# A change to a kernel

A Trainium2 kernel in Tile. Each change is traced through the code before it is run; then its result is given, and at the end why.

## The inputs

From the reference program:

~~~python
D_MODEL = 1024
BATCH = 1
SEQ = 256
DEPTH = 2
HEAD_DIM = 64
EPS = 1e-6
SWA_Q_HEADS = 8
SWA_KV_HEADS = 2
SWA_GROUP = SWA_Q_HEADS // SWA_KV_HEADS
WINDOW = 128
BLOCK = 128
SWA_WIDTH = SWA_Q_HEADS * HEAD_DIM
KV_WIDTH = SWA_KV_HEADS * HEAD_DIM
SSM_WIDTH = D_MODEL // 2
SSM_GROUP_CH = 16
SSM_GROUPS = SSM_WIDTH // SSM_GROUP_CH
SSM_STATE = 64
DT_MIN = 0.001
DT_MAX = 0.1
EVEN_IN = SWA_WIDTH + 2 * KV_WIDTH + SSM_WIDTH
EVEN_MIX = SWA_WIDTH + SSM_WIDTH
SB_HEADS = D_MODEL // HEAD_DIM
SB_WIDTH = SB_HEADS * HEAD_DIM
SB_BLOCK = 128
D_FF = -(-8 * D_MODEL // (3 * 256)) * 256
N_EVEN = (DEPTH + 1) // 2
N_ODD = DEPTH // 2
DEPTH_2 = 1
GLA_HEADS = 4
GLA_DK = 64
GLA_DV = 128
GLA_LOWRANK = 16
GLA_TAU = 16.0
GLA_CHUNK = 64
MOBA_HEADS = 8
MOBA_DH = 64
MOBA_BLOCK = 256
MOBA_TOPK = 3
MOBA_QCHUNK = 128
REL_BUCKETS = 32
REL_MAX_DIST = 128
MEM_LEN = 256
MEM_HEADS = 4
MEM_DH = 128
N_GROUPS = 4
EXPERTS_PER_GROUP = 8
N_EXPERTS = N_GROUPS * EXPERTS_PER_GROUP
def setup_inputs(seed=0):
    out = dict(first_inputs(seed))
    for name, value in second_inputs(seed + 1).items():
        if name != "x":
            out[name + "_2"] = value
    return out
def setup_inputs(seed=0):
    import zlib
    import numpy as np
    out = dict(_drawn_inputs(seed))
    spreads = {}
    factors = {'even_norm': 3.682,
     'q_norm': 5.761,
     'k_norm': 8.0,
     'sinks': 4.31,
     'ssm_a_re': 56.502,
     'ssm_c_im': 2.692,
     'ssm_b_glu': 8.0,
     'odd_norm': 2.729,
     'g_mem_2': 8.0,
     'g_mix_2': 3.109,
     'b_alpha_2': 3.601,
     'g_gla_head_2': 3.69,
     'g_cross_2': 8.0,
     'b_router_group_2': 28.896,
     'b_router_expert_2': 57.288,
     'g_final_2': 8.057,
     'g_moe_2': 8.0,
     'w_router_group_2': 2.77,
     'w_router_expert_2': 2.835}
    for name, (base, spread) in spreads.items():
        noise = np.random.default_rng([zlib.crc32(name.encode()), seed]).standard_normal(out[name].shape)
        drawn = base * np.exp(spread * noise) if base else spread * noise
        out[name] = __import__('jax').numpy.asarray(drawn.astype(out[name].dtype))
    for name, factor in factors.items():
        out[name] = (out[name] * factor).astype(out[name].dtype)
    return out
~~~

## The kernel

This version passes the check below. Parts that the changes do not touch are left out, as marked.

~~~python
import math
from contextlib import ExitStack
import numpy as np
import concourse.bass as bass
import concourse.tile as tile
from concourse import mybir
F32 = mybir.dt.float32
F32R = mybir.dt.float32r
BF16 = mybir.dt.bfloat16
I32 = mybir.dt.int32
AF = mybir.ActivationFunctionType
OP = mybir.AluOpType
AX = mybir.AxisListType
PSUM = bass.MemoryType.PSUM
P = 128
S = 256
D = 1024
# ... lines 18 to 24 stand in the diff
def bias_onehot():
    i = np.arange(512)
    dist = i - 127
    n = np.maximum(dist, 0)
    nf = np.maximum(n, 1).astype(np.float32)
    large = 16 + (np.log(nf / np.float32(16)) / np.float32(math.log(8.0))
                  * np.float32(16)).astype(np.int32)
# ... lines 32 to 37 left out
class K:
# ... lines 39 to 42 left out
    def pool(self, name, bufs=1, ctx=None, **kw):
# ... lines 44 to 52 left out
    def ps(self, name="ps"):
        return self.psum.tile([P, 512], F32, tag="ps", name=name)
# ... lines 55 to 59 left out
    def mm(self, out, lhsT, rhs, start, stop, **kw):
        self.lastmm = self.nc.tensor.matmul(out, lhsT, rhs, start=start, stop=stop, **kw).ins
# ... lines 62 to 66 left out
    def warm(self, ps, n):
        for _ in range(n):
            self.mm(ps[:, 0:P], self.ones, self.ones, True, True)
    def load(self, src):
        n1, n2 = src.shape[1], src.shape[2]
        w = self.wtile(n1, n2)
        with self.after(*self.queue):
            ins = self.nc.sync.dma_start(w, src).ins
# ... lines 75 to 77 left out
    def wtile(self, n1, n2):
        self.nw += 1
        return self.wrot[self.nw % len(self.wrot)]().rearrange("p (a b) -> p a b", a=n1)
    def grow(self, name, nw, nh, nt, ctx=None):
        ctx = ctx or self.ctx
        keep = self.wrot, self.hrot, self.trot
        def back():
            self.wrot, self.hrot, self.trot = keep
        ctx.callback(back)
# ... lines 87 to 94 left out
    def base(self):
        ctx = ExitStack()
        keep = self.wrot, self.hrot, self.nw, self.nh
        def back():
            self.wrot, self.hrot, self.nw, self.nh = keep
        ctx.callback(back)
        self.wrot, self.hrot, self.nw, self.nh = self.wbase, self.hbase, -1, -1
        return ctx
    def pre_next(self):
        if self.nexts:
            next(self.nexts.pop(0))
# ... lines 106 to 110 left out
    def split(self, w):
        n1, n2 = w.shape[1], w.shape[2]
        self.nh += 1
        t = self.hrot[self.nh % len(self.hrot)]().rearrange("p (c a b) -> p c a b", c=2, a=n1)
        h, l = t[:, 0], t[:, 1]
        with self.after(*self.hold):
            self.last = self.put_split(h, l, w, self.low)
# ... lines 118 to 132 left out
    def put_split(self, h, l, src, eng=None):
        return (self.nc.scalar.activation(h, src, AF.Copy).ins,
                (eng or self.nc.vector).tensor_tensor(l, src, h.bitcast(F32), op=OP.subtract).ins)
    def rsqrt(self, y, v, scale, pool, v2=None):
        V = self.nc.vector
        shp = list(v.shape)
# ... lines 139 to 141 left out
        if v2 is not None:
            V.tensor_scalar(x, v, v2, EPS, op0=OP.add, op1=OP.add)
        else:
            V.tensor_scalar(x, v, scale, EPS, op0=OP.mult, op1=OP.add)
        yi = y.bitcast(I32)
        V.tensor_scalar(yi, x.bitcast(I32), 1, None, op0=OP.arith_shift_right)
        V.tensor_scalar(xh, x, -0.5, None, op0=OP.mult)
        V.tensor_scalar(yi, yi, -1, 0x5F3759DF, op0=OP.mult, op1=OP.add)
        for _ in range(3):
# ... lines 151 to 156 left out
    def bcast_row(self, src, n):
        return bass.AP(tensor=src.tensor, offset=src.offset, ap=[[0, P], [1, n]])
    def gain(self, src, q=None):
        g = self.gpool.tile([P, D], F32, tag="gain", name="gain")
        (q or self.nc.gpsimd).dma_start(g, self.bcast_row(src, D))
        return g
    def inv_rms(self, xt):
        ss = self.small.tile([P, 2], F32, tag="ss", name="ss")
        for c in range(2):
            junk = self.junkp.tile([P, 512], BF16, tag="junk", name="junk")
            self.nc.scalar.activation(junk, xt[:, c * 512:(c + 1) * 512], AF.Square, scale=1.0 / 32,
# ... lines 168 to 171 left out
    def xT_pair(self, name):
        return (self.xpool.tile([P, 8, S], F32R, tag="xTh", name=name + "h"),
                self.xpool.tile([P, 8, S], F32R, tag="xTl", name=name + "l"))
    def gemm_ws(self, out, wp, xp, nk=8, f=0, ks=None, first=True, M=P):
        fs = slice(f * P, f * P + M)
        for k in ks or range(nk):
            self.mm3(out, (wp[0][:, k, fs], wp[1][:, k, fs]), (xp[0][:, k], xp[1][:, k]),
                     first and k == 0, k == nk - 1, skip_group_check=ks is not None)
    def gemm_ts(self, ps, halves, xp, cs=(0, 1)):
        for c in cs:
            wp = halves[c]
            for t in range(2):
                tk = slice(t * P, (t + 1) * P)
                for k in range(4):
                    kk = 4 * c + k
                    xh, xl = xp[0][:, kk, tk], xp[1][:, kk, tk]
                    o = ps[:, t * 256:(t + 1) * 256]
                    first = kk == 0 and t == 0
                    self.mm(o, xh, wp[0][:, k], first, False, skip_group_check=True)
                    self.mm(o, xh, wp[1][:, k], False, False, skip_group_check=True)
                    self.mm(o, xl, wp[0][:, k], False, kk == 7, skip_group_check=True)
    def ffn(self, x, i):
        nc, a = self.nc, self.a
        V = nc.vector
        wg, wu, wd = a["ffn_w_gate"][i], a["ffn_w_up"][i], a["ffn_w_down"][i]
        n = DFF // 256
        def gate_up(j):
            ld = [self.load_cols(w, j * 256) for w in (wg, wu)]
# ... lines 200 to 205 left out
        with ExitStack() as ctx:
# ... lines 207 to 209 left out
            hq = [[] for _ in range(n)]
            def down(j):
                return hq[j], self.wrows(wd, j * 256)
            for j in range(n):
                wp = gate_up(j) if j else w0
                ps = [self.ps("gu") for _ in range(2)]
                for ks in ((range(4), range(4, 8)) if j == 0 else (range(8),)):
                    for f in range(2):
                        for c in range(2):
                            self.gemm_ws(ps[f][:, c * S:(c + 1) * S], wp[f][c], xp, ks=ks, first=c == 0)
                            if j + f + c + ks[0] == 0:
                                nrm.part(1, 1)
                if j == 0:
                    r, R = nrm.both()
                    Rb = R[:, None].to_broadcast([P, 2, S])
# ... lines 225 to 233 left out
                if 0 < j < n - 1:
                    piece = down(j - 1)
# ... lines 236 to 238 left out
            late = [down(n - 2), down(n - 1)]
            self.finish(x, acc, late, False)
    def ktiles(self, m):
        return [(m[0][:, k], m[1][:, k]) for k in range(m[0].shape[1])]
# ... lines 243 to 245 left out
    def accumulate(self, acc, pieces, t, first, last, cs=(0, 1)):
        ts = slice(t * P, (t + 1) * P)
        k = [(lhs[f], wp[f]) for lhs, wp in pieces for f in range(len(lhs))]
        for c in cs:
            cols = slice(c * 512, (c + 1) * 512)
            for i, ((lh, ll), (wh, wl)) in enumerate(k):
                self.mm3(acc[t][c], (lh[:, ts], ll[:, ts]), (wh[:, 0, cols], wl[:, 0, cols]),
                         first and i == 0, last and i == len(k) - 1)
    def out_proj(self, x, pieces, mp, skew=1, hooks=(), acc=None):
# ... lines 255 to 286 left out
    def even(self, x):
# ... lines 288 to 306 left out
        for f in range(2):
            cs = slice(f * P, (f + 1) * P)
# ... lines 309 to 323 left out
        tw, order = [], []
        for c in range(2):
# ... lines 326 to 328 left out
            if c == 0:
                with self.after(*self.hold):
                    tw.append(self.split(tu[0][:, :, 0:P]))
                order = self.last
# ... lines 333 to 342 left out
        after = self.last[0]
# ... lines 344 to 432 left out
        def pieces(j):
            self.low = nc.gpsimd if j < 2 else None
            if j == 1:
                self.hold = [mixed]
            if j >= 2:
                return self.wrows(wo, j * 256)
            wt = self.wtile(2, D)
            for gq in range(2):
                src = bass.AP(tensor=wo.tensor, offset=wo.offset + (gq * 256 + j * 64) * D,
                              ap=[[D, 64], [128 * D, 2], [1, D]])
                nc.sync.dma_start(wt[64 * gq:64 * gq + 64], src)
            return [self.split(wt[:, f:f + 1]) for f in range(2)]
# ... lines 445 to 453 left out
        for sq, hs in ((qT, slice(0, 8)), (junk, slice(8, 10))):
# ... lines 455 to 496 left out
        self.last = self.put_split(mix[:, 0, :, ts], mix[:, 1, :, ts], o.rearrange("p (k n) -> p k n", k=4))
    def parity(self, nh):
        return list(range(0, nh, 2)) + list(range(1, nh, 2))
    def soft_exp(self, pool, s, nh, nk, score, bias, scale, sink8, rq=None):
        nc = self.nc
        order = self.parity(nh)
# ... lines 503 to 505 left out
        src = []
# ... lines 507 to 539 left out
    def transpose_p(self, pool, dst, s, den, nh, nk, diag=False):
# ... lines 541 to 547 left out
        for c in range(0, nh if not diag else 0, 4):
            hs = slice(c, c + 4)
# ... lines 550 to 561 left out
    def odd(self, x):
        nc, a = self.nc, self.a
        V = nc.vector
# ... lines 565 to 584 left out
        for c in (0, 2, 4, 5):
            cs = slice(c * P, (c + 1) * P)
# ... lines 587 to 600 left out
        for j in range(4):
# ... lines 602 to 604 left out
            for t in range(2):
                nc.scalar.activation(v[:, t, j * 256:(j + 1) * 256], pvs[j][:, t * 256:(t + 1) * 256], AF.Copy,
                                     scale=r[:, t:t + 1])
# ... lines 608 to 649 left out
    def stick(self, pp, q, k, v, mix, i):
        nc = self.nc
        V = nc.vector
# ... lines 653 to 662 left out
        nc.scalar.activation(e, e, AF.Exp, scale=-1.0)
        nc.scalar.activation(e, e, AF.Ln, bias=1.0)
        V.scalar_tensor_tensor(sp, zv, 0.0, e, op0=OP.max, op1=OP.add)
        for cs, n in ((slice(512, 768), P), (slice(0, 512), S)):
# ... lines 667 to 680 left out
        ps = z0
        for par in range(2):
            pr = slice(64 * par, 64 * par + 64)
            hs = slice((2 * i + par) * 64, (2 * i + par) * 64 + 64)
# ... lines 685 to 688 left out
    def bias_table(self, tp, ctx):
        nc = self.nc
        bias = tp.tile([P, 8, 256], F32, name="bias")
        oh = self.b8("oh")
        val, oh = oh[0:8, 512:1024], oh[0:33, 0:512]
# ... lines 694 to 699 left out
        ps = self.pa("bt")
# ... lines 701 to 707 left out
    def mixer(self, x):
        nc, a = self.nc, self.a
        V, G = nc.vector, nc.gpsimd
# ... lines 711 to 718 left out
        mp = self.pool("mix", 1, ctx)
# ... lines 720 to 742 left out
        for j in range(2):
            for t in range(2):
                nc.scalar.activation(rg[:, t, j * 256:(j + 1) * 256], pr[j][:, t * 256:(t + 1) * 256], AF.Silu,
                                     scale=r[:, t:t + 1])
# ... lines 747 to 767 left out
        for j in range(2):
            ps = self.ps("gv")
            ts(ps, 512 + j * 256)
            for t in range(2):
                nc.scalar.activation(vg[:, t, j * 256:(j + 1) * 256], ps[:, t * 256:(t + 1) * 256], AF.Copy,
                                     scale=r[:, t:t + 1])
# ... lines 774 to 777 left out
        ps = self.ps("alr")
# ... lines 779 to 783 left out
        ps = self.ps("la")
# ... lines 785 to 795 left out
        V.scalar_tensor_tensor(la, la, 0.0, d1, op0=OP.min, op1=OP.subtract)
        V.tensor_tensor_scan(cum, self.seg, la, 0.0, op0=OP.mult, op1=OP.add)
# ... lines 798 to 805 left out
        nc.scalar.activation(e2, d1, AF.Exp, scale=-1.0 / 16)
        nc.scalar.activation(e1, d1, AF.Exp, scale=1.0 / 16)
        nc.scalar.activation(e3, d2, AF.Exp, scale=-1.0 / 16)
        nc.scalar.activation(e4, cum, AF.Exp, scale=1.0 / 16)
        qb = self.b8("gqk").rearrange("p (i n) -> p i n", i=4)
        q, qs, ks, kl = [qb[:, i] for i in range(4)]
        V.scalar_tensor_tensor(two(q), two(psk[0]), 0.125, Rb, op0=OP.mult, op1=OP.mult)
        V.tensor_tensor(two(kr), two(psk[1]), Rb, op=OP.mult)
        V.tensor_tensor(ks, kr, e2, op=OP.mult)
        V.tensor_tensor(qs, q, e1, op=OP.mult)
        V.tensor_tensor(kl, kr, e3, op=OP.mult)
        V.tensor_tensor(q, q, e4, op=OP.mult)
# ... lines 818 to 831 left out
        for j in range(2):
            ps = self.ps("mv")
            ts(ps, 2576 + j * 256)
            for t in range(2):
                nc.scalar.activation(vm[:, t, j * 256:(j + 1) * 256], ps[:, t * 256:(t + 1) * 256], AF.Copy,
                                     scale=r[:, t:t + 1])
# ... lines 838 to 855 left out
        mg = [self.b8("merged", F32R).rearrange("p (k n) -> p k n", k=8) for _ in range(2)]
        wpj = [a["w_proj_gla_2"][0], a["w_proj_moba_2"][0]]
        for j in range(2):
            tw = [self.load(wpj[c][:, j * 512:(j + 1) * 512].rearrange("(k p) n -> p k n", p=P))
                  for c in range(2)]
            for f in range(4):
# ... lines 862 to 865 left out
                for c, o in enumerate((og, om)):
# ... lines 867 to 888 left out
        ps = self.pa("mo")
# ... lines 890 to 896 left out
    def gla(self, mp, qe, qs, ks, kl, vg, rg, e4, og):
        nc = self.nc
        V = nc.vector
# ... lines 900 to 902 left out
        for par in range(2):
# ... lines 904 to 906 left out
            for t in range(2):
                for f in range(2):
                    for n in range(2):
                        sl = tok(t, f, n)
                        self.mm(pv[64 * n:64 * n + 64, t, f], ks[pr, sl], qs[pr, sl], True, True)
            am = mp.tile([P, 4, 64], F32, name=f"att{par}")
            V.tensor_tensor(am, ps[:, 0:256].rearrange("p (m c) -> p m c", c=64),
                            self.causal64[:, None, :].to_broadcast([P, 4, 64]), op=OP.mult)
            att.append(am.rearrange("p (t f) c -> p t f c", t=2))
        ps = self.pa("klT")
        for t in range(2):
            for f in range(2):
                nc.tensor.transpose(ps[:, (2 * t + f) * P:(2 * t + f + 1) * P],
                                    kl[:, f * S + t * P:f * S + (t + 1) * P], self.ident)
        klt = mp.tile([P, 2, 2, P], F32)
        nc.scalar.activation(klt, ps.rearrange("p (t f n) -> p t f n", t=2, f=2), AF.Copy)
        yield
        pk = [self.pa("kv0"), self.pa("kv1")]
        for n in range(3):
            t, cp = divmod(n, 2)
            cr = slice(64 * cp, 64 * cp + 64)
            for f in range(2):
                for par in range(2):
                    h = 2 * f + par
                    self.mm(pk[cp][64 * par:64 * par + 64, t * 256 + f * P:t * 256 + (f + 1) * P],
                            klt[cr, t, f, 64 * par:64 * par + 64], vg[cr, t, h * P:(h + 1) * P], True, True)
        st = mp.tile([P, 768], F32, tag="st", name="st").rearrange("p (n f v) -> p n f v", n=3, f=2)
        nc.scalar.activation(st[:, 0], pk[0][:, 0:256].rearrange("p (f n) -> p f n", f=2), AF.Copy)
        for n in (1, 2):
            t, cp = divmod(n, 2)
            for f in range(2):
                last = f * S + n * 64 + 63
                V.scalar_tensor_tensor(st[:, n, f], st[:, n - 1, f], e4[:, last:last + 1],
                                       pk[cp][:, t * 256 + f * P:t * 256 + (f + 1) * P],
# ... lines 941 to 944 left out
        for t in range(2):
# ... lines 946 to 951 left out
            nc.scalar.activation(os_[:, t], ps, AF.Copy)
        for par in range(2):
# ... lines 954 to 956 left out
            for n in (1, 2, 3):
                t, cp = divmod(n, 2)
                for f in range(2):
                    self.mm(pv[64 * cp:64 * cp + 64, t, f], qe[pr, f * S + n * 64:f * S + n * 64 + 64],
# ... lines 961 to 971 left out
        for t in range(2):
            hs = slice(4 * t, 4 * t + 4)
            V.tensor_tensor(s4[:, hs], o4[:, hs], rs[:, hs, None].to_broadcast([P, 4, P]), op=OP.mult)
            nc.gpsimd.tensor_tensor(sq[:, t], sq[:, t], rg[:, t], op=OP.mult)
        yield
        for t in range(2):
            ps = self.pa("ogT")
            for i in range(4):
                nc.tensor.transpose(ps[:, i * P:(i + 1) * P], sq[:, t, i * P:(i + 1) * P], self.ident)
# ... lines 981 to 983 left out
    def mem_norm(self):
        nc, a = self.nc, self.a
        self.memctx = ExitStack()
        self.early = [self.pool("e0", 1, side="right")]
        mem = self.early[0].tile([P, 2048], F32, tag="w", name="mem").rearrange("p (t n) -> p t n", t=2)
# ... lines 989 to 994 left out
        nc.gpsimd.tensor_tensor(mem, mem, mn.g[:, None].to_broadcast([P, 2, D]), op=OP.mult)
        yield
        self.early.append(self.pool("e1", 1, side="right"))
# ... lines 998 to 1000 left out
        mn.part(0, 0)
        yield
        mn.part(0, 1)
        mn.part(1, 0)
        yield
        mn.part(1, 1)
        self.mem_n = mT, r, mn.spread(r)
        yield
    def mem(self, x):
        nc, a = self.nc, self.a
        V = nc.vector
# ... lines 1012 to 1022 left out
        self.grow("ch", 0, 4, 0, ctx)
        mp = self.pool("mem", 1, ctx)
# ... lines 1025 to 1029 left out
        lv = [bp().rearrange("p (k n) -> p k n", k=8) for _ in range(2)]
# ... lines 1031 to 1036 left out
        def keys(j):
            ps = self.ps("ck")
            for f in range(2):
                self.gemm_ws(ps[:, f * S:(f + 1) * S], w0[j][f], mT)
                if j + f == 0:
                    nrm.part(1, 1)
            V.tensor_tensor(k[:, 2 * j:2 * j + 2], ps.rearrange("p (t n) -> p t n", t=2),
                            Rm[:, None].to_broadcast([P, 2, S]), op=OP.mult)
        keys(0)
        wp = [[self.split(w[:, :, f * P:(f + 1) * P]) for f in range(2)] for w in lq]
        pq = [self.ps("cq") for _ in range(2)]
# ... lines 1048 to 1051 left out
        for j in range(2):
            V.tensor_tensor(qT[:, 2 * j:2 * j + 2], pq[j].rearrange("p (t n) -> p t n", t=2),
                            R[:, None].to_broadcast([P, 2, S]), op=OP.mult)
# ... lines 1055 to 1057 left out
        for j in range(2):
# ... lines 1059 to 1063 left out
            for t in range(2):
                nc.scalar.activation(v[:, t, j * 256:(j + 1) * 256], ps[:, t * 256:(t + 1) * 256], AF.Copy,
                                     scale=rm[:, t:t + 1])
# ... lines 1067 to 1074 left out
    def cross(self, pool, b, t, qT, k, v, om):
# ... lines 1076 to 1080 left out
        pT = self.transpose_p(pool, b[:, 1024:], att, den, 4, S)
        yield
        ps = self.pa("co")
        for i, h in enumerate(self.parity(4)):
            for b in range(2):
                self.mm(ps[:, h * P:(h + 1) * P], v[:, b, h * P:(h + 1) * P], pT[:, b, i], b == 0, b == 1)
        self.put_split(om[:, 0, :, ts], om[:, 1, :, ts], ps.rearrange("p (k n) -> p k n", k=4))
# ... lines 1088 to 1098 stand in the diff
        o = pool.tile([P, 2, n], F32, name=name)
        V.tensor_tensor_scan(c.rearrange("p t n -> p (t n)"), seg[:, 0:2 * n], ge.rearrange("p t n -> p (t n)"), 0.0,
                             op0=OP.mult, op1=OP.add)
        V.scalar_tensor_tensor(o, c, 1.0, ge, op0=OP.is_equal, op1=OP.mult)
        return o
    def route(self, pool, lg, seg4, seg8):
        nc = self.nc
        V = nc.vector
# ... lines 1107 to 1111 left out
        def over(m, n):
            return m[..., None].to_broadcast(list(m.shape) + [n])
        m1, m2, gm = t2("m1", 4), t2("m2", 4), t2("gm")
        e32, ge, em = t2("e32", 32), t2("ge", 4), t2("em", 32)
        V.tensor_reduce(m1, groups(el), axis=AX.X, op=OP.max)
        V.tensor_reduce(gm, gl, axis=AX.X, op=OP.max)
        V.tensor_tensor(groups(e32), groups(el), over(m1, 8), op=OP.is_ge)
        V.tensor_tensor(ge, gl, over(gm, 4), op=OP.is_ge)
# ... lines 1120 to 1122 left out
        V.tensor_reduce(m2, groups(em), axis=AX.X, op=OP.max)
        V.tensor_tensor(groups(o1), groups(o1), over(og, 8), op=OP.mult)
        V.tensor_tensor(groups(e32), groups(em), over(m2, 8), op=OP.is_ge)
        o2 = self.first_of(pool, e32, seg8, 32, "o2")
        V.tensor_tensor(groups(o2), groups(o2), over(og, 8), op=OP.mult)
        A, Wt = pool.tile([P, 2, 32], BF16, name="A"), t2("Wt", 32)
        V.tensor_tensor(A, o1, o2, op=OP.add)
# ... lines 1130 to 1136 left out
        V.tensor_tensor(p2, m2, m1, op=OP.subtract)
        nc.scalar.activation(p2, p2, AF.Exp)
        V.tensor_scalar(d, p2, 1.0, None, op0=OP.add)
        V.reciprocal(d, d)
        V.tensor_tensor(d, d, over(gs, 4), op=OP.mult)
        V.tensor_tensor(p2, d, p2, op=OP.mult)
        V.tensor_tensor(groups(Wt), groups(o1), over(d, 8), op=OP.mult)
        V.tensor_tensor(groups(o2), groups(o2), over(p2, 8), op=OP.mult)
        V.tensor_tensor(Wt, Wt, o2, op=OP.add)
        yield Wt
    def moe(self, x):
        nc, a = self.nc, self.a
        V = nc.vector
        wg, wu, wd = (a[n][0] for n in ("w_exp_gate_2", "w_exp_up_2", "w_exp_down_2"))
        xT = self.xpool.tile([P, 8, S], F32, tag="xTh", name="rT")
# ... lines 1152 to 1155 left out
        ctx = ExitStack()
        b = self.wbase[0]
        self.queue = [self.lastdma]
        def w1(i):
            pool = self.pool(f"moew{i}", 1, ctx)
            return lambda: pool.tile([P, 2048], F32, tag="w", name="w")
        mw = [w1(i) for i in range(9)]
# ... lines 1163 to 1170 stand in the diff
        seg4 = mp.tile([P, 8], F32)
        seg8 = mp.tile([P, 64], F32)
        for q, n in ((seg4, 4), (seg8, 8)):
            nc.gpsimd.memset(q, 1.0)
            nc.gpsimd.memset(q.rearrange("p (m n) -> p m n", n=n)[:, :, 0:1], 0.0)
        lg = mp.tile([P, 2, 36], F32, name="lg")
        pl = [self.ps("rt") for _ in range(2)]
        for t in range(2):
            if t:
                nrm.part(1, 1)
# ... lines 1181 to 1190 left out
        A = next(routes)
        ps = self.ps("rk")
        self.mm(ps[:, 0:64], self.before, A.rearrange("p t n -> p (t n)"), True, False)
        self.mm(ps[:, 32:64], self.ones16, A[:, 0], False, True)
        with self.after(self.lastmm):
            self.warm(warm, 5)
        rk = mp.tile([P, 2, 32], F32, name="rk")
# ... lines 1198 to 1210 stand in the diff
            for c in range(2):
                for k0 in range(4 * c, 4 * c + 4, n):
# ... lines 1213 to 1229 stand in the diff
            ot = mp.tile([P, 2, P], F32, tag="ot", name="ot")
# ... lines 1231 to 1268 stand in the diff
                xe = next(nxt)
                next(nxt)
# ... lines 1271 to 1297 stand in the diff
        self.spill(x, xo, nrm, r, rk, A, Wt, mp, gf, o)
        ctx.close()
    def final_gain(self):
        nc = self.nc
        w = self.wtile(2, D)
        row = self.a["g_final_2"]
        nc.sync.dma_start(w[0:1, 1], row.rearrange("(o n) -> o n", o=1))
        for c in range(2):
            cs = slice(c * 512, (c + 1) * 512)
            ps = self.ps("gf")
            self.mm(ps, self.ones[0:1], w[0:1, 1, cs], True, True)
            nc.scalar.activation(w[:, 0, cs], ps, AF.Copy)
        return w[:, 0]
    def final(self, x, g, o, fin, t, c):
        nc = self.nc
        V = nc.vector
        xs, gs, os_ = [[v[:, t, k * 512:(k + 1) * 512] if v is not g else v[:, k * 512:(k + 1) * 512]
# ... lines 1315 to 1320 left out
        V.scalar_tensor_tensor(os_[1], xs[1], r, gs[1], op0=OP.mult, op1=OP.mult)
        nc.scalar.activation(os_[0], os_[0], AF.Copy, scale=r)
        for k in range(2):
            nc.sync.dma_start(self.out[0, t * P:(t + 1) * P, k * 512:(k + 1) * 512], os_[k])
    def spill(self, x, xo, nrm, r, rk, A, Wt, mp, gf, o):
        nc, a, tc = self.nc, self.a, self.tc
        V = nc.vector
        ps = self.ps("cnt")
# ... lines 1329 to 1335 left out
        wg, wu, wd = (a[n][0] for n in ("w_exp_gate_2", "w_exp_up_2", "w_exp_down_2"))
        with tc.If(most > CAP):
            with tc.tile_pool(name="spd", bufs=1, space=bass.MemoryType.DRAM) as dp:
                dw = dp.tile([P, 2, 32], F32, name="dw")
                wv = mp.tile([P, 2, 32], F32, name="wv")
                V.scalar_tensor_tensor(wv, rk, float(CAP), Wt, op0=OP.is_gt, op1=OP.mult)
                nc.sync.dma_start(dw, wv)
                R = nrm.spread(r)
                xT = self.wtile(8, S)
                for t in range(2):
                    for c in range(2):
                        ps = self.ps("spT")
                        for i in range(4):
                            k = 4 * c + i
                            nc.tensor.transpose(ps[:, i * P:(i + 1) * P], x[:, t, k * P:(k + 1) * P], self.ident)
                        ks = slice(4 * c, 4 * c + 4)
                        V.tensor_tensor(xT[:, ks, t * P:(t + 1) * P], ps.rearrange("p (k n) -> p k n", k=4),
                                        self.gcol[:, ks, None].to_broadcast([P, 4, P]), op=OP.mult)
                hT = self.wtile(8, S)
                hT, up = hT[:, 0:4], hT[:, 4]
                cg = [self.wtile(4, 512) for _ in range(2)]
                cd = [self.wtile(2, D) for _ in range(2)]
                with tc.For_i(0, 32) as e:
                    we = mp.tile([P, 2, 1], F32, name="we")
                    nc.sync.dma_start(we, dw[:, :, bass.ds(e, 1)])
                    for i, w in enumerate((wg, wu)):
# ... lines 1362 to 1364 left out
                        for f in range(4):
# ... lines 1366 to 1369 left out
                            if i == 0:
                                V.tensor_tensor(hT[:, f], ps[:, 0:S], R, op=OP.mult)
                                nc.scalar.activation(hT[:, f], hT[:, f], AF.Silu)
                            else:
                                V.tensor_tensor(up, ps[:, 0:S], R, op=OP.mult)
                                V.tensor_tensor(hT[:, f], hT[:, f], up, op=OP.mult)
                    for c in range(2):
                        nc.sync.dma_start(cd[c], wd[bass.ds(e, 1), c * 256:(c + 1) * 256, :]
                                          .rearrange("o (k p) n -> p (o k) n", p=P))
                    for t in range(2):
                        for c in range(2):
                            y = self.ps("spy")
                            for f in range(4):
                                self.mm(y, hT[:, f, t * P:(t + 1) * P],
                                        cd[f // 2][:, f % 2, c * 512:(c + 1) * 512], f == 0, f == 3)
                            xs = xo[:, t, c * 512:(c + 1) * 512]
                            V.scalar_tensor_tensor(xs, y, we[:, t], xs, op0=OP.mult, op1=OP.add)
                fin = Norm(self, xo, None, None, (), pool=mp)
                for t in range(2):
                    for c in range(2):
                        self.final(xo, gf, o, fin, t, c)
# ... lines 1391 to 1393 left out
    def consts(self):
        nc = self.nc
        cp = self.cpool
        self.ones = cp.tile([P, P], F32, name="ones")
        nc.vector.memset(self.ones, 1.0)
        self.ident = cp.tile([P, P], F32, name="ident")
        nc.gpsimd.memset(self.ident, 1.0)
        self.made = nc.gpsimd.affine_select(out=self.ident, in_=self.ident, pattern=[[-1, P]],
                                            compare_op=OP.is_equal, fill=0.0, base=0, channel_multiplier=1).ins
    def late_consts(self):
        nc = self.nc
        cp = self.pool("late", side="right")
        self.ones16 = cp.tile([P, P], BF16, name="ones16")
        nc.gpsimd.memset(self.ones16, 1.0)
        self.before = cp.tile([P, P], BF16, name="before")
        nc.gpsimd.memset(self.before, 1.0)
        nc.gpsimd.affine_select(out=self.before, in_=self.before, pattern=[[1, P]], compare_op=OP.is_gt,
                                fill=0.0, base=0, channel_multiplier=-1)
        a = self.a
        self.wr = cp.tile([P, 8, 36], F32, name="wr")
        nc.gpsimd.dma_start(self.wr[:, :, 0:4], a["w_router_group_2"][0].rearrange("(k p) n -> p k n", p=P))
# ... lines 1415 to 1420 stand in the diff
    def run(self):
        nc, a = self.nc, self.a
        self.cpool = self.pool("const")
        self.small = self.pool("small", 2)
        self.gpool = self.pool("gain", 1)
        self.junkp = self.pool("junk", 1)
        self.xpool = self.pool("xT", 1)
# ... lines 1428 to 1433 left out
        x = self.cpool.tile([P, 2, D], F32, name="x")
# ... lines 1435 to 1439 left out
        names = [name for name, _ in stages]
        stages = stages[:names.index(self.stop)] if self.stop in names else stages
        self.nexts = [s for _, s in stages]
# ... lines 1443 to 1449 left out
        for _, stage in stages:
            if stage in self.nexts:
                self.pre_next()
            for _ in stage:
# ... lines 1454 to 1460 left out
class Norm:
    def __init__(self, k, x, g_row, name, xp=None, g=None, pool=None):
        self.k, self.x, self.pool = k, x, pool or k.nrm
        self.g = k.gain(g_row) if g is None and g_row is not None else g
        self.xp = k.xT_pair(name) if xp is None else xp
# ... lines 1466 to 1468 left out
    def part(self, t, c):
        k = self.k
        cs = slice(c * 512, (c + 1) * 512)
        if self.g is not None:
            if self.xg is None or (t, c) == (1, 1) and not self.kept:
                self.xg = k.xgbuf().rearrange("p (t n) -> p t n", t=2)
            k.nc.vector.tensor_tensor(self.xg[:, t, cs], self.x[:, t, cs], self.g[:, cs], op=OP.mult)
        xg = self.x if self.xg is None else self.xg
        ps = k.ps("psT")
        for i in range(4):
            k.turned = k.nc.tensor.transpose(ps[:, i * P:(i + 1) * P], xg[:, t, (4 * c + i) * P:(4 * c + i + 1) * P], k.ident).ins
        sl = (slice(None), slice(4 * c, 4 * c + 4), slice(t * P, (t + 1) * P))
        pv = ps.rearrange("p (k n) -> p k n", k=4)
        if self.gc:
            gc, tmp = self.gc
            k.nc.vector.tensor_tensor(tmp[sl], pv, gc[:, sl[1], None].to_broadcast([P, 4, P]), op=OP.mult)
            pv = tmp[sl]
        if len(self.xp) == 1:
            k.nc.scalar.activation(self.xp[0][sl], pv, AF.Copy)
        else:
            ins = k.put_split(self.xp[0][sl], self.xp[1][sl], pv)
            if self.pool is k.nrm:
                k.hold = list(ins)
    def keep(self, xg):
        self.xg, self.kept = xg, True
    def rms(self):
        k, nc, pool = self.k, self.k.nc, self.pool
        V = nc.vector
        ss = pool.tile([P, 2, 2], F32, tag="nss", name="nss")
        for t in range(2):
            for c in range(2):
                junk = k.junkp.tile([P, 512], BF16, tag="junk", name="junk")
                nc.scalar.activation(junk, self.x[:, t, c * 512:(c + 1) * 512], AF.Square, scale=1.0 / 32,
# ... lines 1502 to 1506 left out
    def rms_part(self, t, c):
        k, nc, pool = self.k, self.k.nc, self.pool
        V = nc.vector
        if self.r is None:
# ... lines 1511 to 1514 left out
        nc.scalar.activation(junk, self.x[:, t, c * 512:(c + 1) * 512], AF.Square, scale=1.0 / 32,
# ... lines 1516 to 1522 left out
        V.tensor_scalar(u, y, y, v, op0=OP.mult, op1=OP.mult)
        V.scalar_tensor_tensor(self.r[:, t:t + 1], u, 1.5, y, op0=OP.add, op1=OP.mult)
    def spread(self, r):
        k, nc, pool = self.k, self.k.nc, self.pool
        V = nc.vector
        dg = k.nrm.tile([P, 2, P], F32, tag="ndg", name="ndg")
        V.tensor_tensor(dg, k.ident[:, None].to_broadcast([P, 2, P]), r[:, :, None].to_broadcast([P, 2, P]),
                        op=OP.mult)
        ps = k.ps("R")
        k.mm(ps[:, 0:S], k.ones, dg.rearrange("p t n -> p (t n)"), True, True)
        R = pool.tile([P, S], F32, tag="nR", name="nR")
        nc.scalar.activation(R, ps[:, 0:S], AF.Copy)
# ... lines 1535 to 1538 left out
class S5:
# ... lines 1540 to 1543 left out
    def load_first(self):
# ... lines 1545 to 1548 left out
        for i, n in enumerate(("ssm_a_re", "ssm_a_im")):
# ... lines 1550 to 1559 left out
    def load_b(self):
        nc, a = self.nc, self.k.a
        self.bn = self.r0[:, 1024:1536].rearrange("p (c s q) -> p c s q", c=2, s=16)
        for c, n in enumerate(("ssm_b_re", "ssm_b_im")):
            nc.sync.dma_start(self.bn[:, c], bass.AP(tensor=a[n].tensor, offset=a[n].offset,
                                                     ap=[[16, P], [2048, 16], [1, 16]]))
    def load_rest(self):
# ... lines 1567 to 1572 left out
        for c, n in enumerate(("ssm_c_re", "ssm_c_im")):
# ... lines 1574 to 1581 left out
    def cmul(self, out, f, y, n):
        V = self.nc.vector
# ... lines 1584 to 1586 left out
        V.tensor_tensor(t1, f[:, 0:n], y[:, 1:2].to_broadcast(shp), op=OP.mult)
        V.tensor_tensor(t2, f[:, 1:n + 1], y[:, 0:1].to_broadcast(shp), op=OP.mult)
# ... lines 1589 to 1592 left out
    def scalars(self):
        nc, k, sp = self.nc, self.k, self.sp
        V = nc.vector
        sm, cx = self.sm, self.cx
        raw = self.raw
        V.tensor_copy(raw[:, 2].rearrange("s (g n) -> s g n", g=2), self.ldt[:, :, None].to_broadcast([16, 2, 64]))
        ps = k.pa("s5p")
        for i in range(3):
            self.first = nc.tensor.transpose(ps[:, i * 16:(i + 1) * 16], raw[:, i], k.ident[0:16, 0:16]).ins
# ... lines 1602 to 1606 left out
        V.tensor_tensor(th, ai, dt, op=OP.mult)
        V.tensor_tensor(adt, ar, dt, op=OP.mult)
        nc.scalar.activation(mag, adt, AF.Exp)
        kk = sm("kk")
        r = cx("r", 2)
        magic = 12582912.0
        V.tensor_scalar(kk, th, 1.0 / (2.0 * math.pi), magic, op0=OP.mult, op1=OP.add)
        V.tensor_scalar(kk, kk, -magic, None, op0=OP.add)
        V.scalar_tensor_tensor(r[:, 0], kk, -TWO_PI_1, th, op0=OP.mult, op1=OP.add)
        V.scalar_tensor_tensor(r[:, 0], kk, -TWO_PI_2, r[:, 0], op0=OP.mult, op1=OP.add)
        V.scalar_tensor_tensor(r[:, 0], kk, -TWO_PI_3, r[:, 0], op0=OP.mult, op1=OP.add)
# ... lines 1618 to 1624 left out
        mb = mag[:, None].to_broadcast([P, 2, 16])
# ... lines 1626 to 1634 left out
        V.tensor_tensor(t1, t3[:, 1:3], pr3[:, 0:1].to_broadcast([P, 2, 16]), op=OP.mult)
        V.tensor_tensor(t2, t3[:, 0:2], pr3[:, 1:2].to_broadcast([P, 2, 16]), op=OP.mult)
        V.tensor_tensor(t1, t1, t2, op=OP.add)
        w = cx("w")
        V.tensor_tensor(w[:, 0:2], t1, den[:, None].to_broadcast([P, 2, 16]), op=OP.mult)
# ... lines 1640 to 1646 left out
        V.tensor_tensor(self.mag4, mag, mag, op=OP.mult)
        V.tensor_tensor(self.mag4, self.mag4, self.mag4, op=OP.mult)
# ... lines 1649 to 1656 left out
        V, G = nc.vector, nc.gpsimd
# ... lines 1658 to 1690 left out
        V = nc.vector
# ... lines 1692 to 1707 left out
        k, V = self.k, self.nc.vector
# ... lines 1709 to 1711 left out
    def factors(self):
        nc, k, sp = self.nc, self.k, self.sp
        self.cd = cd = sp.tile([P, 2, 16, 16], F32, name="cd")
        for c in range(2):
# ... lines 1716 to 1720 left out
            for g in range(2):
                pr = slice(64 * g, 64 * g + 64)
                nc.scalar.activation(cd[pr, c].rearrange("p (j t) q -> p j t q", j=4), pv[pr, g], AF.Copy,
                                     scale=1.0 - 2.0 * c)
        ps = k.pa("s5d")
# ... lines 1726 to 1728 left out
    def outputs(self):
        nc, k, sp = self.nc, self.k, self.sp
        G = nc.gpsimd
        self.KT = k.xpool.tile([P, 16, 4, 32], F32, tag="xTh", name="KT")
# ... lines 1733 to 1737 left out
        for i in range(5):
            order = k.after(*([self.clear] if i > 3 else []))
# ... lines 1740 to 1773 left out
    def shuffle(self, uT):
        k = self.k
        self.U = self.sp.tile([P, 4, 4, 64], F32, name="U")
        for c in range(2):
            up = k.ps("U")
            for j in range(2):
                for b in range(4):
                    k.mm(up[32 * b:32 * b + 32, j * 256:(j + 1) * 256],
                         k.ident[:, 64 * c + 32 * j:64 * c + 32 * j + 32], uT[:, :, b], True, True,
                         tile_position=(0, 32 * b))
# ... lines 1784 to 1794 left out
        V = nc.vector
# ... lines 1796 to 1821 left out
    def gate(self, bglu, mix):
        nc, k = self.nc, self.k
        V = nc.vector
# ... lines 1825 to 1828 left out
        for b in range(4):
            for j in range(4):
                k.mm(yt[b // 2][32 * j:32 * j + 32, (b % 2) * 256:(b % 2) * 256 + 256],
                     k.ident[:, 32 * b:32 * b + 32], yg[:, j].rearrange("p t a -> p (t a)"), True, True,
                     tile_position=(0, 32 * j))
        yb = k.r8("yhl", F32R).rearrange("p (c k n) -> p c k n", c=2, k=4)
        yh, yl = yb[:, 0], yb[:, 1]
        for c in range(2):
            src = yt[c].rearrange("p (b t a) -> p b t a", b=2, t=4)
# ... lines 1838 to 1877 left out
~~~

## The check

Each version is built for the chip and then run in the instruction-level simulator with its race detector on. The run must end, and the outputs must be finite and agree with the reference within bounds. A version can fail by a data race, a semaphore race, a deadlock, NaN or inf, wrong values, a read of memory that it has not written, or a refusal by the build. The simulator fills memory that was never written with NaN and refuses most reads of bytes that still belong to an earlier tile. Tile gives a tile its slot at its first write; tiles of one tag take their slots in the order in which the code first writes them, while other ready work may be reordered; a deadlock over slots is found when the kernel is built.

## Change 1, to the kernel above

~~~diff
--- before.py
+++ after.py
@@ -18,7 +18,7 @@
 EPS = 1e-6
 NEG = -1e30
 DFF = 2816
-CAP = 64
+CAP = 32
 TWO_PI_1 = 6.28125
 TWO_PI_2 = 0.0019350051879882812
 TWO_PI_3 = 2.0 * math.pi - TWO_PI_1 - TWO_PI_2
@@ -1088,11 +1088,14 @@
     def moe_loads(self):
         self.early = [lambda v=v: v.tile([P, 2048], F32, tag="w", name="w") for v in self.early] + [self.trot[-1]]
         self.first = []
-        for w, (c, i) in zip(self.early, ((0, 0), (0, 1), (1, 0))):
+        for i, w in enumerate(self.early):
             w = w().rearrange("p (k n) -> p k n", k=4)
-            self.nc.sync.dma_start(w, self.a["w_exp_gate_2"][0][i, c * 512:(c + 1) * 512, :]
-                                   .rearrange("(k p) n -> p k n", p=P))
+            self.nc.sync.dma_start(w, self.in_rows(self.a["w_exp_gate_2"][0][i], 0))
             self.first.append(w)
+    def in_rows(self, w, c):
+        return w.rearrange("(p c k) n -> c p k n", c=2, k=4)[c]
+    def out_rows(self, w, c):
+        return w.rearrange("(p c k) n -> c p k n", c=2, k=2)[c]
     def first_of(self, pool, ge, seg, n, name):
         V = self.nc.vector
         c = pool.tile([P, 2, n], F32, name="fo_c", tag=f"fo_c{n}")
@@ -1163,8 +1166,7 @@
         mp = self.pool("moe", 1, ctx)
         hb = [lambda: self.hbpool.tile([P, 2048], F32, tag="wh", name="w")] * 2
         self.wrot = (self.early + self.trot[:1] + [b, lambda: self.xpool.tile([P, 2048], F32, tag="xTl", name="w"), b, b]
-                     + hb + mw[4:5] + hb + [mw[i] for i in (8, 7, 0, 3, 2, 1, 5, 6)]
-                     + [lambda: self.xpool.tile([P, 2048], F32, tag="xTh", name="w")])
+                     + hb + mw[4:5] + hb + [mw[i] for i in (8, 7, 0, 3, 2, 1, 5, 6)])
         self.nw = 2
         io = mp.tile([P, CAP], F32)
         nc.gpsimd.iota(io, pattern=[[1, CAP]], base=1, channel_multiplier=0, allow_small_or_imprecise_dtypes=True)
@@ -1198,13 +1200,17 @@
         V.scalar_tensor_tensor(rk, ps[:, 0:64].rearrange("p (t n) -> p t n", t=2), 1.0, A, op0=OP.add, op1=OP.mult)
         pctx = ExitStack()
         acc = self.accs(pctx)
+        xk = self.xpool.tile([P, 2, 8, P], F32, tag="xTh", name="xk")
+        for t in range(2):
+            nc.scalar.activation(xk[:, t], x[:, t].rearrange("s (p k) -> s k p", k=8), AF.Copy, scale=r[:, t:t + 1])
+        oh = {}
+        def four(m):
+            return m.rearrange("p t (i n) -> p t i n", i=4)
+        def over(m, p):
+            return m[:, :, 4 * p:4 * p + 4, None].to_broadcast([P, 2, 4, CAP])
         def gather(p):
-            oh = mp.tile([P, 2, P], F32, tag="oh", name="oh")
-            for t in range(2):
-                for i in range(2):
-                    e = 2 * p + i
-                    V.tensor_scalar(oh[:, t, i * CAP:(i + 1) * CAP], io, rk[:, t, e:e + 1], r[:, t:t + 1],
-                                    op0=OP.is_equal, op1=OP.mult)
+            oh[p] = mp.tile([P, 2, P], F32, tag=f"oh{p % 2}", name="oh")
+            V.tensor_tensor(four(oh[p]), io[:, None, None].to_broadcast([P, 2, 4, CAP]), over(rk, p), op=OP.is_equal)
             xe = mp.tile([P, 8, P], F32, tag="xe", name="xe")
             yield xe
             n = 4 if p else 2
@@ -1213,17 +1219,13 @@
                     ps = self.ps("xg")[:, 0:n * P].rearrange("p (k n) -> p k n", k=n)
                     for i in range(n):
                         for t in range(2):
-                            self.mm(ps[:, i], x[:, t, (k0 + i) * P:(k0 + i + 1) * P], oh[:, t], t == 0, t == 1)
+                            self.mm(ps[:, i], xk[:, t, k0 + i], oh[p][:, t], t == 0, t == 1)
                     ks = slice(k0, k0 + n)
-                    V.tensor_tensor(xe[:, ks], ps, self.gcol[:, ks, None].to_broadcast([P, n, P]), op=OP.mult)
+                    V.tensor_tensor(xe[:, ks], ps, self.gcol8[:, ks, None].to_broadcast([P, n, P]), op=OP.mult)
                 yield
         def scatter(p):
-            ow = mp.tile([P, 2, P], F32, tag="ow", name="ow")
-            for t in range(2):
-                for i in range(2):
-                    e = 2 * p + i
-                    V.tensor_scalar(ow[:, t, i * CAP:(i + 1) * CAP], io, rk[:, t, e:e + 1], Wt[:, t, e:e + 1],
-                                    op0=OP.is_equal, op1=OP.mult)
+            ow = oh.pop(p)
+            V.tensor_tensor(four(ow), four(ow), over(Wt, p), op=OP.mult)
             ps = self.ps("owT")
             for t in range(2):
                 nc.tensor.transpose(ps[:, t * P:(t + 1) * P], ow[:, t], self.ident)
@@ -1231,38 +1233,40 @@
             V.tensor_copy(ot, ps[:, 0:256].rearrange("p (t n) -> p t n", t=2))
             return ot
         def pieces(src, fine):
-            src = [v.rearrange("(k p) n -> p k n", p=P) for v in src]
+            n1, n2 = src[0].shape[1:]
             if not fine:
                 return [self.first.pop(0) if self.first else self.load(v) for v in src]
-            w = [self.wtile(4, 512) for _ in src]
-            for k in range(4):
-                for i in range(2):
+            w = [self.wtile(n1, n2) for _ in src]
+            for k in range(n1):
+                for i in range(4):
                     with self.after(*self.queue):
                         self.queue = [nc.sync.dma_start(w[i][:, k], src[i][:, k]).ins]
             return w
+        def part(m, k, i):
+            return m[:, k, CAP * i:CAP * i + CAP]
         nxt = gather(0)
         xe = next(nxt)
         next(nxt)
         Wt = next(routes)
-        for p in range(16):
-            last = p == 15
-            if last:
-                gf = self.final_gain()
+        for p in range(8):
+            last = p == 7
             y = self.gpool.tile([P, 2, 512], F32, tag="gain", name="y")
             hs = []
             for w in (wg, wu):
                 ps = self.ps("gu")
                 for c in range(2):
-                    ch = pieces([w[2 * p + i, c * 512:(c + 1) * 512, :] for i in range(2)], last and w is wu and c == 1)
-                    order = [(k, i) for k in range(4) for i in range(2)]
-                    for k, i in sorted(order, key=lambda o: o[1]) if p == 0 and w is wg and c == 0 else order:
-                        self.mm(ps[64 * i:64 * i + 64, :], xe[:, 4 * c + k, 64 * i:64 * i + 64],
-                                ch[i][:, k], c == 0 and k == 0, c == 1 and k == 3)
+                    ch = pieces([self.in_rows(w[4 * p + i], c) for i in range(4)], last and w is wu and c == 1)
+                    for k in range(4):
+                        for i in range(4):
+                            self.mm(ps[CAP * i:CAP * i + CAP, :], part(xe, 4 * c + k, i), ch[i][:, k],
+                                    c == 0 and k == 0, c == 1 and k == 3, tile_position=(0, CAP * i))
                     next(nxt, None)
                 hs.append(ps)
             s = y[:, 0]
             nc.scalar.activation(s, hs[0], AF.Silu)
-            V.tensor_tensor(s, s, hs[1], op=OP.mult)
+            sk = y[:, 1].rearrange("s (k p) -> s k p", k=4)
+            turn = "s (k p) -> s k p" if last else "s (p k) -> s k p"
+            V.tensor_tensor(sk, s.rearrange(turn, k=4), hs[1].rearrange(turn, k=4), op=OP.mult)
             ot = scatter(p)
             if not last:
                 nxt = gather(p + 1)
@@ -1271,27 +1275,45 @@
                 next(nxt)
             else:
                 self.tc.keep_in_program_order(nc.scalar.preload_act_table_set("sqrt_and_others"))
-                o, xo = self.wtile(2, D), self.wtile(2, D)
+                gf = self.final_gain()
+                o = self.wtile(2, D)
+                xo = self.xpool.tile([P, 2, D], F32, tag="xTh", name="xo")
                 fin = Norm(self, xo, None, None, (), pool=mp)
             ps = self.ps("hT")
             for f in range(4):
-                nc.tensor.transpose(ps[:, f * P:(f + 1) * P], s[:, f * P:(f + 1) * P], self.ident)
+                nc.tensor.transpose(ps[:, f * P:(f + 1) * P], sk[:, f], self.ident)
             hT = mp.tile([P, 4, P], F32, tag="hT", name="hT")
             nc.scalar.activation(hT, ps.rearrange("p (f n) -> p f n", f=4), AF.Copy)
-            for h in range(2):
-                cs = slice(h * 512, (h + 1) * 512)
-                ch = pieces([wd[2 * p + i, :, cs] for i in range(2)], last)
-                yp = self.ps("y")
-                for k in range(4):
-                    for i in range(2):
-                        self.mm(yp[64 * i:64 * i + 64, :], hT[:, k, 64 * i:64 * i + 64], ch[i][:, k], k == 0, k == 3)
+            yps = [None, None]
+            def down(h, k, ch, kk):
+                if yps[h] is None:
+                    yps[h] = self.ps("y")
+                for i in range(4):
+                    self.mm(yps[h][CAP * i:CAP * i + CAP, :], part(hT, k, i), ch[i][:, kk],
+                            k == 0, k == 3, tile_position=(0, CAP * i))
+            def back(h):
                 if h == 0 or last:
-                    nc.scalar.activation(y[:, h], yp, AF.Copy)
+                    nc.scalar.activation(y[:, h], yps[h], AF.Copy)
                 else:
-                    V.tensor_copy(y[:, h], yp)
+                    V.tensor_copy(y[:, h], yps[h])
                 for t in range(2):
                     self.mm(acc[t][h], ot[:, t], y[:, h], p == 0, last)
-                    if last:
+            if not last:
+                for c in range(2):
+                    ch = pieces([self.out_rows(wd[4 * p + i], c) for i in range(4)], False)
+                    for k in range(2):
+                        for h in range(2):
+                            down(h, 2 * c + k, [v[:, :, h * 512:(h + 1) * 512] for v in ch], k)
+                for h in range(2):
+                    back(h)
+            else:
+                for h in range(2):
+                    cs = slice(h * 512, (h + 1) * 512)
+                    ch = pieces([wd[4 * p + i, :, cs].rearrange("(k p) n -> p k n", p=P) for i in range(4)], True)
+                    for k in range(4):
+                        down(h, k, ch, k)
+                    back(h)
+                    for t in range(2):
                         V.tensor_tensor(xo[:, t, cs], x[:, t, cs], acc[t][h], op=OP.add)
                         self.final(xo, gf, o, fin, t, h)
         pctx.close()
@@ -1415,6 +1437,8 @@
         nc.gpsimd.dma_start(self.wr[:, :, 4:36], a["w_router_expert_2"][0].rearrange("(k p) n -> p k n", p=P))
         self.gcol = cp.tile([P, 8], F32, name="gcol")
         nc.gpsimd.dma_start(self.gcol, a["g_moe_2"][0].rearrange("(k p) -> p k", p=P))
+        self.gcol8 = cp.tile([P, 8], F32, name="gcol8")
+        nc.gpsimd.dma_start(self.gcol8, a["g_moe_2"][0].rearrange("(p k) -> p k", k=8))
         self.br = cp.tile([P, 36], F32, name="br")
         nc.gpsimd.dma_start(self.br[:, 0:4], self.bcast_row(a["b_router_group_2"][0], 4))
         nc.gpsimd.dma_start(self.br[:, 4:36], self.bcast_row(a["b_router_expert_2"][0], 32))
~~~

### Trace

1. Hunks in order.
- `CAP` 64 to 32: four experts per 128 slots, and a lower spill threshold.
- `moe_loads`: preloads through the new `in_rows`; `out_rows` added.
- `wrot` loses its `xTh` entry, leaving 21.
- New `xk` on tag `xTh`; `oh` on tags `oh0`/`oh1`; `ow` becomes `oh` in place.
- `gather` multiplies `xk` by 0/1 `oh` and uses `gcol8`.
- `pieces` takes shaped views in fours.
- Gate/up matmuls use 32-partition column tiles with `tile_position`; `s` is permuted into `sk` in `y[:, 1]`.
- `final_gain` moves later, and `xo` goes to `xTh`.
- Down projection keeps two `ps` tiles open.
- `gcol8` gets a DMA in `late_consts`.

2. Do rows and features agree? `in_rows` splits 1024 rows as `(p c k)`, so row = 8p + 4c + k. `xk[:, t]` is `"s (p k) -> s k p"` with k=8, so `xk[:, t, j]` holds features 8p + j. The matmul reads `part(xe, 4 * c + k, i)`, so j = 4c + k and the rows agree. `gcol8` is `"(p k) -> p k"`, giving g[8p + j], indexed by the same `ks`. Its DMA is the writer, in the same pool as `gcol`. The factor `r` left the one-hot and sits in the `xk` activation scale, applied once. Both agree.

3. Down projection, trips 0 to 6: `out_rows` row = 4p + 2c + kk, and `down` gets k = 2c + kk. `sk` is `"s (p k) -> s k p"` with k=4, so `sk[:, k]` holds features 4p + k, and its transpose puts p on partitions. They match. Trip 7: `turn` is `"s (k p) -> s k p"`, feature 128k + p, and the pieces are `wd[...]` as `"(k p) n -> p k n"`. They match too, columns staying in natural order for `xo`.

4. One-hot shapes. `four(oh[p])` is [128, 2, 4, 32]; `io[:, None, None]` is [128, 1, 1, 32] broadcast to that; `over(rk, p)` is [128, 2, 4, 1] broadcast. That is three free dimensions, as in `groups(e32)` against `over(m1, 8)` in `route`. `io` starts at 1, so an unassigned rank 0 matches nothing, and a rank above 32 matches nothing and is left to `spill`. All operands are SBUF on VectorE. The shape holds.

5. Is `oh` altered before `gather` has read it? For p=0, `next(nxt)` twice gives `xe` and c=0; the first `next(nxt, None)` in trip 0 does c=1; `scatter(0)` comes after both weights. Later trips run all three `next` calls before the trip starts. After that the generator only ends, so `oh.pop(p)` breaks no access. `Wt = next(routes)` comes before trip 0. Tags alternate: `oh0` is rewritten by `gather(2)`, after the transposes of `scatter(0)`. The in-place multiply follows the matmul reads by tracked dependency. The order stands.

6. `xTh` slot. Its previous tenant is `rT`, read by the router matmuls before `lg`; `xk` comes after the rank matmuls. `xk` is 2·8·128·4 = 8192 bytes, and `xTh` is 8·256·4 = 8192. `xo` takes the slot at p=7; the last `xk` read is `gather(7)`, emitted in trip 6. As `wrot` lost its `xTh` entry, no weight tile intrudes. No cycle here.

7. Column tiles. `ps[32i:32i+32, :]` with M=32, K=128 and `tile_position=(0, 32i)` is the form that `shuffle` uses. Four groups interleave in one bank, each starting with c=0, k=0. The Trainium skill (PSUM) gives the zero region as the bank times the quadrants written; with M=32 that is exactly one quadrant, so no group clears another's bits. All four share row tile 0, so the different-row-tile hazard does not arise. For `down`, `yps[0]` and `yps[1]` are separate tiles, hence separate banks, each started at k=0. Closed.

8. PSUM slots. The loop holds `hs[0]` and `hs[1]`, then `owT`, xg, `hT`, and `yps` two at once. `hs` is dead once `sk` is written. Two live `y` tiles need no more than the two live `gu` tiles did. The `sk` multiply has one PSUM input, `hs[1]`; `s` is in SBUF. `y[:, 1]` is rewritten by `back(1)` after the transposes read `sk`. Closed.

9. Weight rotation. Residues: 0-2 early, 3 `trot[0]`, 4 b, 5 `xTl`, 6-7 b, 8-9 hb, 10 mw4, 11-12 hb, 13-20 mw. Groups of four: trip 0 gate c=0 pops three of `self.first` and loads residue 3; c=1 takes 4-7, three b tiles; up c=0 takes 8-11, three hb tiles. Can four tiles be live together? Matmuls run k outer, i inner, so all four are wanted. That asks for three slots in b and in `hbpool`. Those counts are on left-out lines; the list names b three times and hb four, which fits three and four slots, while fewer than three would make a cycle unless matmuls are reordered. Nothing printed shows fewer, so this stays a residual risk.

10. End of the rotation. Trips 0 to 6 take 7·24 = 168 tiles and trip 7's gate and up 16, so `gf` is tile 184, residue 16, and `o` is 185, residue 17. The last `wd` tiles are 186 to 193, residues 18, 19, 20, 0 to 4. `spill` takes 194 to 199, residues 5 to 10. None meets 16 or 17, so `gf` and `o` survive into `final` inside the spill. The prior tenant of residue 16 is tile 163, a trip-6 `wd` tile, already read. No cycle.

11. Spill. `wv` uses `rk > float(CAP)` with the new 32, and the dispatched part covers 1 to 32, so no token is counted twice or lost. It is more likely to be entered now; it writes `xo`, `xT`, `hT`, `cg` and `cd` before reading them on the printed lines. `gcol`, in the old order, serves its natural-order `xT`. The lines for `most` are left out.

12. Space. `oh0` + `oh1` is 2·1024 bytes, as `oh` + `ow` was; `io` shrinks by 128 bytes; `gcol8` adds 32. The growth is negligible.

13. Fine loads. `n1, n2 = src[0].shape[1:]` gives 4, 512 in both fine cases; four tiles are written row by row, every k and i covered. Closed.

14. Weighing: mapping, slots and quadrants all close. The riskiest new access is the four-way interleaved column tiles, closed by `tile_position=(0, CAP * i)` with M=32 meeting one quadrant each. What remains is unseen: slot counts of b and hb, where a shortfall would be a build-time deadlock, and the busier spill. The forecast is a pass.

Verdict before the run: it passes the check (chance of passing: 76 in 100).

### Result

The version passed the check. It also gave the right result on a Trainium2 chip.

## Why change 1 passed

A near version deadlocked:

~~~text
DeadlockException: Deadlock detected!
Tile w_11046 (needed by I-11050, InstDMACopy from kernel.py::1243) is waiting for a slot of tag 'w' (without tag= or offset=, a tile's tag is its name) of pool 'e0' (bufs=1); all of that tag's slots are held by w_10907.
If the tiles on a line above must be live at the same time, raise bufs= for their tag or give some of them another tag.
  line 1898, in kernel: with tile.TileContext(nc) as tc:
~~~

From that version to this one:

~~~diff
--- before.py
+++ after.py
@@ -1251,6 +1251,4 @@
         for p in range(8):
             last = p == 7
-            if last:
-                gf = self.final_gain()
             y = self.gpool.tile([P, 2, 512], F32, tag="gain", name="y")
             hs = []
@@ -1278,5 +1276,7 @@
             else:
                 self.tc.keep_in_program_order(nc.scalar.preload_act_table_set("sqrt_and_others"))
-                o, xo = self.wtile(2, D), self.wtile(2, D)
+                gf = self.final_gain()
+                o = self.wtile(2, D)
+                xo = self.xpool.tile([P, 2, D], F32, tag="xTh", name="xo")
                 fin = Norm(self, xo, None, None, (), pool=mp)
             ps = self.ps("hT")
~~~

The change could most easily have broken in the 21-entry rotation `wrot`. `wtile` hands out its entries in turn, each trip takes 24 tiles, and `gf` and `o` stay live until `final`.

Trips 0 to 6 use tiles 0 to 167. In the near version `gf` was taken at the top of trip 7. That is tile 168, residue 0, the first early entry, pool `e0`. Gate and up then took 169 to 184, `o` and `xo` 185 and 186, and the `wd` tiles began at 187. The third of them, 189, is residue 0 again.

That fits the message: a DMA needs a slot of `e0` (bufs=1), held by `w_10907`, which by this count is `gf`: of trip 7's fine loads only tile 189 falls on residue 0, and the tile before it there is 168. `final` reads `gf` only after `acc`, and `acc` needs those loads, so the wait closes on itself.

Here `gf = self.final_gain()` comes after gate and up. It is tile 184, residue 16, and `o` is 185, residue 17. The `wd` tiles 186 to 193 use residues 18 to 20 and 0 to 4. The spill's six use 5 to 10. Neither held slot is asked for again. `xo` sits on `xTh`, outside the rotation.

The rule comes from the code's slot order and the message: a tile whose read depends on later loads must not own a slot that those loads need.

The trace in hindsight. Step 10 decided it: its tile numbers recount correctly and keep `gf` and `o` clear of later loads.

Step 11 is false on one point: the spill "writes `xo`, `xT`, `hT`, `cg` and `cd` before reading them". It reads `xo` in `V.scalar_tensor_tensor(xs, y, we[:, t], xs, ...)`; the write is earlier, in `moe`, from `acc`. The fill of `cg` is on left-out lines.

Step 9 rested on unprinted slot counts of `b` and `hbpool`; the successful build settles that no slot cycle arises there. Step 11 also left the lines for `most` open. The pass does not show whether the spill branch ran.

To carry over. When tiles come from a fixed rotation and one stays live to the end, number the allocations from where it is taken to its last read, and check that none returns to its single-buffer slot.
